# A change to a kernel

A Trainium2 kernel in raw Bass for eight cores. Each change is traced through the code before it is run; then its result is given, and at the end why.

## The inputs

From the reference program:

~~~python
D_MODEL = 2048
BATCH = 4
SEQ = 2048
DEPTH = 1
MLA_HEADS = 8
MLA_NOPE = 128
MLA_ROPE = 64
MLA_QK = MLA_NOPE + MLA_ROPE
MLA_V = 128
Q_LORA = 512
KV_LORA = 256
ROPE_THETA = 10000.0
Q_BLOCK = 128
ML_HEADS = 8
ML_DQK = 128
ML_DV = 128
ML_CONV = 4
ML_CHUNK = 64
F_BIAS_LO = 3.0
F_BIAS_HI = 6.0
MLA_W = MLA_HEADS * MLA_V
ML_W = ML_HEADS * ML_DV
N_GROUPS = 4
EXP_PER_GROUP = 8
N_EXPERTS = N_GROUPS * EXP_PER_GROUP
TOP_K = 2
D_FF_EXPERT = 512
EPS = 1e-6
IN_SIZES = (Q_LORA, KV_LORA, MLA_ROPE, 2 * ML_HEADS * ML_DQK, ML_HEADS * ML_DV, ML_W, ML_HEADS, ML_HEADS, D_MODEL, D_MODEL)
IN_COLS = Q_LORA + KV_LORA + MLA_ROPE + 2 * ML_HEADS * ML_DQK + ML_HEADS * ML_DV + ML_W + 2 * ML_HEADS + 2 * D_MODEL
def setup_inputs(seed: int = 0) -> dict:
    key = jax.random.key(seed)
    ks = jax.random.split(key, 32)
    L = DEPTH
    f32 = jnp.float32
    def nrm(k, shape, fan_in):
        return jax.random.normal(k, shape, f32) * (fan_in ** -0.5)
    def gain(k, shape):
        return 1.0 + 0.02 * jax.random.normal(k, shape, f32)
    def bias(k, shape, s=0.01):
        return s * jax.random.normal(k, shape, f32)
    f_bias = jnp.linspace(F_BIAS_LO, F_BIAS_HI, ML_HEADS, dtype=f32)
    b_mlstm_gates = jnp.stack([bias(ks[13], (L, ML_HEADS), 0.1), f_bias[None, :] + bias(ks[14], (L, ML_HEADS), 0.1)], axis=1)
    positions = jnp.arange(SEQ, dtype=jnp.int32)[None, :] + jax.random.randint(ks[2], (BATCH, 1), 0, 1024, dtype=jnp.int32)
    return {
        "x": jax.random.normal(ks[0], (BATCH, SEQ, D_MODEL), f32),
        "c": jax.random.normal(ks[1], (BATCH, D_MODEL), f32),
        "positions": positions,
        "w_ada": nrm(ks[3], (L, D_MODEL, 6 * D_MODEL), D_MODEL),
        "b_ada": bias(ks[4], (L, 6 * D_MODEL), 0.02),
        "norm_mix_g": gain(ks[5], (L, D_MODEL)),
        "w_in": nrm(ks[6], (L, D_MODEL, IN_COLS), D_MODEL),
        "q_a_norm_g": gain(ks[7], (L, Q_LORA)),
        "w_uq": nrm(ks[8], (L, Q_LORA, MLA_HEADS * MLA_QK), Q_LORA),
        "kv_a_norm_g": gain(ks[9], (L, KV_LORA)),
        "w_ukv": nrm(ks[10], (L, KV_LORA, MLA_HEADS * (MLA_NOPE + MLA_V)), KV_LORA),
        "q_norm_g": gain(ks[11], (L, MLA_QK)),
        "k_norm_g": gain(ks[12], (L, MLA_QK)),
        "conv_w": nrm(ks[15], (L, ML_CONV, 2 * ML_HEADS * ML_DQK), ML_CONV),
        "conv_b": bias(ks[16], (L, 2 * ML_HEADS * ML_DQK)),
        "b_mlstm_gates": b_mlstm_gates,
        "mlstm_norm_g": gain(ks[17], (L, ML_W)),
        "w_proj_a": nrm(ks[18], (L, MLA_W, D_MODEL), MLA_W),
        "w_proj_b": nrm(ks[19], (L, ML_W, D_MODEL), ML_W),
        "w_out": nrm(ks[20], (L, D_MODEL, D_MODEL), D_MODEL),
        "norm_ffn_g": gain(ks[21], (L, D_MODEL)),
        "w_group": nrm(ks[22], (L, D_MODEL, N_GROUPS), D_MODEL),
        "b_group": bias(ks[23], (L, N_GROUPS)),
        "w_router": nrm(ks[24], (L, D_MODEL, N_EXPERTS), D_MODEL),
        "b_router": bias(ks[25], (L, N_EXPERTS)),
        "w_gate_e": nrm(ks[26], (L, N_EXPERTS, D_MODEL, D_FF_EXPERT), D_MODEL),
        "w_up_e": nrm(ks[27], (L, N_EXPERTS, D_MODEL, D_FF_EXPERT), D_MODEL),
        "w_down_e": nrm(ks[28], (L, N_EXPERTS, D_FF_EXPERT, D_MODEL), D_FF_EXPERT),
    }
~~~

## The kernel

This version passes the check below. Parts that the changes do not touch are left out, as marked.

~~~python
import math
import numpy as np
from collections import Counter
from contextlib import ExitStack
import concourse.bass as bass
import concourse.mybir as mybir
from concourse.bass_utils import run_bass_kernel_spmd
from concourse.alu_op_type import AluOpType as ALU
dt = mybir.dt
AF = mybir.ActivationFunctionType
AX = mybir.AxisListType.X
F32 = dt.float32
BF16 = dt.bfloat16
I32 = dt.int32
D = 2048
S = 2048
NB = 4
T = 1024
KC = 16
H = 8
EPS = 1e-6
N_EXP = 32
CAP = 256
N_UNIT = 7
NBLK = 2 * N_EXP + 2 * N_UNIT
NOWHERE = 4095
DFF = 512
C_G, C_CQ, C_CKV, C_KPE, C_KPES, C_I = 0, 4096, 4608, 4864, 4928, 4992
# ... lines 29 to 35 left out
class Room:
    def __init__(self, big, end, top=0):
        self.big, self.end, self.top = big, end, top
    def get(self, n, dtype, parts=128, shape=None):
        at = self.top
        self.top = at + (n * SIZE[dtype] + 63) // 64 * 64
        assert self.top <= self.end, (self.top, self.end)
        v = self.big[0:parts, at // 2:(at + n * SIZE[dtype]) // 2]
        if dtype != BF16:
            v = v.bitcast(dtype)
        if shape is not None:
            names = " ".join("d%d" % i for i in range(len(shape)))
            v = v.rearrange("p (%s) -> p %s" % (names, names), **{"d%d" % i: int(s) for i, s in enumerate(shape)})
        return v
# ... lines 50 to 52 left out
def build(seen):
    nc = bass.Bass("TRN2", target_bir_lowering=False)
    def din(name, shape, d=F32):
# ... lines 56 to 58 left out
    cT_d = din("cT", [128, KC])
# ... lines 60 to 64 left out
    w_ada = din("w_ada", [24, 128, KC * 512])
    b_ada = din("b_ada", [1, 6 * D])
    w_in = din("w_in", [D, NCOL2])
    w_head = din("w_head", [H, 4, 128, KC * 128])
    w_pack = din("w_pack", [H, 128, 1536])
    w_pab = din("w_pab", [1024, 2 * D])
# ... lines 71 to 73 left out
    w_ge = din("w_gate_e", [N_EXP * 512, 2048])
    w_ue = din("w_up_e", [N_EXP * 512, 2048])
    w_de = din("w_down_e", [N_EXP * 512, 2048])
    rec_d = din("rec", [128, 64], I32)
    out_d = nc.dram_tensor("D_out", [T, D], F32, kind="ExternalOutput").ap()
    wb_d = [nc.dram_tensor("D_bf_" + k, [N_EXP * 128, 8192], BF16, kind="Internal").ap() for k in ("gate", "up", "down")]
    xs_d = nc.dram_tensor("D_xs", [T, D], BF16, kind="Internal").ap()
    slot_d = nc.dram_tensor("D_slot", [128 * NBLK, 4], I32, kind="Internal").ap()
    tab_d = nc.dram_tensor("D_tab", [3, H, T], F32, kind="Internal").ap()
    gt_d = nc.dram_tensor("D_gt", [1, 2 * D], F32, kind="Internal").ap()
    def kview(w, c0, c1):
        return w.rearrange("(kc p) n -> p kc n", p=128)[:, :, c0:c1]
    stack = ExitStack()
    with stack:
# ... lines 88 to 96 left out
        def I(name, *point, by=1):
            count[name] += by
            if point:
                assert (name, point) not in stood, (name, point)
                stood[name, point] = count[name]
            return sem(name), by
        def J(name, *point):
            return I(name, *point, by=16)
        def W(name, *point):
            return sem(name), (1 if seen is None else seen[name, point])
# ... lines 107 to 109 left out
        A = Room(big, SBUF_BYTES)
# ... lines 111 to 132 left out
        cond = A.get(KC, BF16)
        small = Room(big, A.top + 512, A.top)
        A.top += 512
        wgate = A.get(KC * 16, BF16, shape=[KC, 16])
        ada_top = A.top
        cT = A.get(KC, F32)
        wada = [A.get(KC * 512, BF16, shape=[KC, 512]) for _ in range(2)]
        rowb = [A.get(512, F32, parts=1) for _ in range(2)]
        badab = [A.get(512, F32, parts=1) for _ in range(2)]
        A.top = ada_top
        gsc_a = A.get(KC, F32)
        gsc_m = A.get(KC, F32)
        moe_top = A.top
        hT = A.get(KC * T, BF16, shape=[KC, T])
        base_top = A.top
        hmT = A.get(H * T, BF16, shape=[H, T])
        oaT = A.get(H * T, BF16, shape=[H, T])
        r1_top = A.top
        state = A.get(H * 256, F32, shape=[H, 256])
        state_b = A.get(H * 256, BF16, shape=[H, 256])
# ... lines 153 to 157 left out
        qhalo = A.get(H * 3, F32, shape=[H, 3])
        khalo = A.get(H * 3, F32, shape=[H, 3])
# ... lines 160 to 209 left out
        def ada_pe(pe):
# ... lines 211 to 215 left out
            for n in range(9):
                if n < 8:
                    b = take(pe)
                    pe.wait_ge(*W("wada%d" % (n % 2), n))
                    for kc in range(KC):
                        i = pe.matmul(bank(b, parts=1), cond[:, kc:kc + 1], wada[n % 2][:, kc, :], start=(kc == 0), stop=(kc == KC - 1))
# ... lines 222 to 235 left out
            if n >= 2:
                v.wait_ge(*W("pe_ada", "col", n - 2))
            v.tensor_tensor(rowb[n % 2], bank(pe_bank["ada", n], parts=1), badab[n % 2], ALU.add).then_inc(*I("v_ada", "row", n))
        def ada_end_dve(v):
            v.wait_ge(*W("pe_ada", "col", 7))
            v.tensor_copy(modT[:, 0:32], bank(MODPS)[:, 0:32]).then_inc(*I("v_ada", "modT"))
            v.wait_ge(*W("v_ada", "modT"))
            v.scalar_tensor_tensor(gsc_a, modT[:, 16:32], 1.0, smallp[:, SP_GMIX:SP_GMIX + 16], ALU.add, ALU.mult).then_inc(*I("v_ada", "end"))
        later_top = SBUF_BYTES - 4096 - 28672
        A.top = later_top
        wada_l = [x.rearrange("p h t -> p (h t)").rearrange("p (k n) -> p k n", n=512) for x in (oaT, hmT)] + [A.get(KC * 512, BF16, shape=[KC, 512])]
        rowb_l = [A.get(512, F32, parts=1) for _ in range(3)]
        badab_l = [A.get(512, F32, parts=1) for _ in range(3)]
        cosC = A.get(T, BF16, parts=64)
        sinC = A.get(T, BF16, parts=64)
        def later_pool(g, n):
            m = n % 3
            if n >= 11:
                later_gate_pool(g, n - 3)
            if n == 10:
                g.wait_ge(*W("pe_ada", "col", 7))
            g.dma_start(out=wada_l[m].rearrange("p (a k) n -> p a (k n)", a=4), in_=w_ada[n].rearrange("p (a n) -> p a n", a=4)).then_inc(*J("wadl%d" % m, n))
            g.dma_start(out=badab_l[m], in_=b_ada[0:1, n * 512:(n + 1) * 512]).then_inc(*J("badl%d" % m, n))
        def later_gate_pool(g, n):
            g.wait_ge(*W("v_adl", "row", n))
            if 8 <= n < 12 or 20 <= n < 24:
                gg = n - 8 if n < 12 else n - 16
                g.dma_start(out=gt_d[0:1, gg * 512:(gg + 1) * 512], in_=rowb_l[n % 3]).then_inc(*J("gt%d" % (n % 3), n))
        def later_end_pool(g):
            for n in (21, 22, 23):
                later_gate_pool(g, n)
        GATES = ("gt0", 21), ("gt1", 22), ("gt2", 23)
        def later_pe(pe, n):
            later_mm_pe(pe, n)
            later_col_pe(pe, n - 1)
        def later_dve(v, n):
            later_col_dve(v, n - 1)
            later_row_dve(v, n)
        def later_mm_pe(pe, n):
            b = take(pe)
            pe.wait_ge(*W("wadl%d" % (n % 3), n))
            for kc in range(KC):
                i = pe.matmul(bank(b, parts=1), cond[:, kc:kc + 1], wada_l[n % 3][:, kc, :], start=(kc == 0), stop=(kc == KC - 1))
            i.then_inc(*I("pe_adl", "mm", n))
            emptied[b] = ("v_adl", "row", n)
            pe_bank["adl", n] = b
        def later_col_pe(pe, n):
            if 12 <= n < 20:
                b = take(pe)
                pe.wait_ge(*W("v_adl", "row", n))
                for j in range(4):
                    i = pe.matmul(bank(b)[:, j:j + 1], rowb_l[n % 3][0:1, j * 128:(j + 1) * 128], ones_f[0:1, 0:1])
                i.then_inc(*I("pe_adl", "col", n))
                emptied[b] = ("v_adl", "col", n)
                pe_bank["adl", "col", n] = b
        def later_row_dve(v, n):
            v.wait_ge(*W("pe_adl", "mm", n))
            v.wait_ge(*W("badl%d" % (n % 3), n))
            if 12 <= n - 3 < 20:
                v.wait_ge(*W("pe_adl", "col", n - 3))
            elif n >= 11:
                v.wait_ge(*W("gt%d" % (n % 3), n - 3))
            v.tensor_tensor(rowb_l[n % 3], bank(pe_bank["adl", n], parts=1), badab_l[n % 3], ALU.add).then_inc(*I("v_adl", "row", n))
        def later_col_dve(v, n):
            if 12 <= n < 20:
                v.wait_ge(*W("pe_adl", "col", n))
                v.tensor_copy(modT[:, 4 * n:4 * n + 4], bank(pe_bank["adl", "col", n])[:, 0:4]).then_inc(*I("v_adl", "col", n))
# ... lines 303 to 309 stand in the diff
                src = (w_ge, w_ue, w_de)[k][e * 512:(e + 1) * 512, :]
                dst = wb_d[k][e * 128:(e + 1) * 128, :].rearrange("p (a n) -> (p a) n", a=4)
                g.dma_start(out=dst, in_=src).then_inc(*J("conv", i))
        def zeros_pool(g):
            g.memset(state, 0.0).then_inc(*I("g_init"))
            g.memset(state_b, 0.0).then_inc(*I("g_init"))
            g.memset(carry, 0.0).then_inc(*I("g_init", "zeros"))
            g.memset(tabs, NOWHERE).then_inc(*I("g_init", "nowhere"))
            g.wait_ge(*W("g_init", "nowhere"))
            g.dma_start(out=slot_d.rearrange("(p b) c -> p (b c)", p=128), in_=tabs.rearrange("p b c -> p (b c)")).then_inc(*J("nowhere", "all"))
        A.top = work_top
        posi = A.get(2 * T, I32, parts=64)
        ang = A.get(2 * T, F32, parts=64)
        ry = A.get(2 * T, F32, parts=64)
        rkf = A.get(2 * T, F32, parts=64)
        rki = A.get(2 * T, I32, parts=64)
        rwr = A.get(2 * T, F32, parts=64)
        rsf = A.get(2 * T, F32, parts=64)
        def rope_sp(sp):
            sp.dma_start(out=posi, in_=pos_d.to_broadcast([64, 2 * T])).then_inc(*J("posi", "all"))
        def rope_dve(v, part):
            if part == 0:
                v.wait_ge(*W("posi", "all"))
                v.tensor_copy(ang, posi).then_inc(*I("v_rope", "ang0"))
                v.wait_ge(*W("v_rope", "ang0"))
                v.tensor_scalar(ang, ang, invf[0:64, :], None, ALU.mult).then_inc(*I("v_rope", "ang"))
            for name, shift in ((("sin", 0.0),) if part == 0 else (("cos", math.pi / 2),)):
                if part:
                    v.wait_ge(*W("a_rope", "sin"))
                v.wait_ge(*W("v_rope", "ang"))
                v.tensor_scalar(ry, ang, shift, None, ALU.add).then_inc(*I("v_rope", name, 0))
                v.wait_ge(*W("v_rope", name, 0))
                v.tensor_scalar(rkf, ry, 1.0 / (2 * math.pi), None, ALU.mult).then_inc(*I("v_rope", name, 1))
                v.wait_ge(*W("v_rope", name, 1))
                v.tensor_copy(rki, rkf).then_inc(*I("v_rope", name, 2))
                v.wait_ge(*W("v_rope", name, 2))
                v.tensor_copy(rkf, rki).then_inc(*I("v_rope", name, 3))
                for k, c in enumerate((6.28125, 1.9350051879882812e-3, 3.0199160695e-7)):
                    v.wait_ge(*W("v_rope", name, 3 + k))
                    v.scalar_tensor_tensor(ry, rkf, -c, ry, ALU.mult, ALU.add).then_inc(*I("v_rope", name, 4 + k))
                v.wait_ge(*W("v_rope", name, 6))
                v.tensor_scalar(rwr, ry, math.pi, -2 * math.pi, ALU.is_gt, ALU.mult).then_inc(*I("v_rope", name, 7))
                v.wait_ge(*W("v_rope", name, 7))
                v.tensor_tensor(ry, ry, rwr, ALU.add).then_inc(*I("v_rope", name, 8))
                v.wait_ge(*W("v_rope", name, 8))
                v.tensor_scalar(rwr, ry, -math.pi, 2 * math.pi, ALU.is_lt, ALU.mult).then_inc(*I("v_rope", name, 9))
                v.wait_ge(*W("v_rope", name, 9))
                v.tensor_tensor(ry, ry, rwr, ALU.add).then_inc(*I("v_rope", name, 10))
                v.wait_ge(*W("v_rope", name, 10))
                v.tensor_scalar(ry, ry, 3.1415925, -3.1415925, ALU.min, ALU.max).then_inc(*I("v_rope", name, 11))
            if part == 1:
                v.tensor_scalar(sinC, rsf[:, 0:T], sgn[0:64, :], None, ALU.mult).then_inc(*I("v_rope"))
                v.tensor_scalar(sinO, rsf[:, T:2 * T], sgn[0:64, :], None, ALU.mult).then_inc(*I("v_rope", "end"))
        def rope_act(a):
            a.wait_ge(*W("v_rope", "sin", 11))
            a.activation(rsf, ry, AF.Sin).then_inc(*I("a_rope", "sin"))
            a.wait_ge(*W("v_rope", "cos", 11))
            a.activation(cosC, ry[:, 0:T], AF.Sin).then_inc(*I("a_rope"))
            a.activation(cosO, ry[:, T:2 * T], AF.Sin).then_inc(*I("a_rope", "end"))
        A.top = work_top
        nx = [A.get(D, F32) for _ in range(3)]
        nxs = [A.get(D, BF16) for _ in range(2)]
        norm_end = A.top
        nssq = [small.get(1, F32) for _ in range(2)]
        nrstd = [small.get(1, F32) for _ in range(2)]
        def norm_sp(sp, tag, src):
            for tb in range(8):
                if tb >= 3:
                    sp.wait_ge(*W("a_" + tag, "xs", tb - 3))
                sp.dma_start(out=nx[tb % 3], in_=src[tb * 128:(tb + 1) * 128, :]).then_inc(*J("nx%d" % (tb % 3), tag, tb))
# ... lines 380 to 393 left out
        def norm_pe(pe, tag, pieces):
            for tb in range(8):
                pe.wait_ge(*W("a_" + tag, "xs", tb))
                for half in range(2):
# ... lines 398 to 402 left out
                    emptied[b] = ("v_" + tag, "hT", tb, half)
# ... lines 404 to 406 left out
        def norm_dve(v, tag, pieces):
# ... lines 408 to 411 left out
            for tb in range(8):
                if tb + 1 < 8:
                    rstd(tb + 1)
                for half in range(2):
                    v.wait_ge(*W("pe_" + tag, "tr", tb, half))
                    pb = bank(pe_bank[tag, tb, half], BF16)
                    for j in range(8):
                        kc = half * 8 + j
                        i = v.tensor_scalar(hT[:, kc, tb * 128:(tb + 1) * 128], pb[:, j * 128:(j + 1) * 128],
                                            gsc_a[:, kc:kc + 1], sh_a[:, kc:kc + 1], ALU.mult, ALU.add)
                        i.then_inc(*I("v_" + tag, *(("hT", tb, half) if j == 7 else ())))
                if tb in pieces:
                    later_dve(v, pieces[tb])
        def fm(pe, b, w, m, rhs, t0, n, nk=KC, m0=0):
            for kc in range(nk):
                i = pe.matmul(bank(b)[0:m, 0:n], w[:, kc, m0:m0 + m], rhs[:, kc, t0:t0 + n], start=(kc == 0), stop=(kc == nk - 1))
            return i
# ... lines 429 to 446 left out
        def gate_pool(g, tag, t):
            g.dma_start(out=wgate, in_=kview(w_in, C_I, C_I + 16)).then_inc(*J("wg", tag))
        def gate_mm_pe(pe, tag, t):
            pe.wait_ge(*W("wg", tag))
            for tg in range(2):
                for k, m0 in (("i", 0), ("f", 8)):
                    b = take(pe)
                    fm(pe, b, wgate, 8, hT, tg * 512, 512, m0=m0).then_inc(*I("pe_" + tag, k, tg))
# ... lines 455 to 546 left out
        def kv_places():
            k = {"w": A.get(KC * 256, BF16, shape=[KC, 256]), "wpe": A.get(KC * 128, BF16, shape=[KC, 128])}
# ... lines 549 to 555 left out
        def kv_pool(g, tag, k):
            g.dma_start(out=k["w"], in_=kview(w_in, C_CKV, C_CKV + 256)).then_inc(*J("wkv", tag))
            g.dma_start(out=k["wpe"], in_=kview(w_in, C_KPE, C_KPE + 128)).then_inc(*J("wpe", tag))
        def kv_pe(pe, tag, k):
            pe.wait_ge(*W("wkv", tag))
            for tg in range(2):
                for c in range(2):
                    b = take(pe)
                    fm(pe, b, k["w"], 128, hT, tg * 512, 512, m0=c * 128).then_inc(*I("pe_" + tag, "ck", tg, c))
# ... lines 565 to 568 left out
                for n, m0 in ((1, 0), (2, 64)):
                    b = take(pe)
                    fm(pe, b, k["wpe"], 64, hT, tg * 512, 512, m0=m0).then_inc(*I("pe_" + tag, "p", tg, n))
# ... lines 572 to 639 left out
        def ctx_head_pe(pe, hh):
# ... lines 641 to 643 left out
            for tg in range(2):
                b = take(pe)
                fm(pe, b, wk, 128, hT, tg * 512, 512).then_inc(*I(P, "k", hh, tg))
# ... lines 647 to 649 left out
            fm(pe, b, wq, 128, hT, T - 3, 3).then_inc(*I(P, "pq", hh))
            emptied[b] = (VS, "qhalo", hh)
            pe_bank["mc", "pq", hh] = b
            for tg in range(2):
                b = take(pe)
                fm(pe, b, wv, 128, hT, tg * 512, 512).then_inc(*I(P, "v", hh, tg))
# ... lines 656 to 731 left out
        A.top = work_top
# ... lines 733 to 735 left out
        A.top = ctx_top
        ws_c = [A.get(3 * KC * 128, BF16, shape=[3, KC * 128]) for _ in range(2)]
        ctx_head_top = A.top
        A.top = max(ctx_head_top, norm_end)
        kv_c = kv_places()
        ws_c[0] = A.get(3 * KC * 128, BF16, shape=[3, KC * 128])
        assert A.top <= later_top
        A.top = ctx_head_top
        hp_c = ctx_head_places()
        assert A.top <= later_top
        A.top = work_top
# ... lines 747 to 750 left out
        A.top = max(A.top, norm_end)
        kv_o = kv_places()
        wcq = A.get(KC * 512, BF16, shape=[KC, 512])
# ... lines 754 to 756 left out
        gap_top = A.top
        ws_o = [A.get(KC * 128, BF16, shape=[KC, 128]) for _ in range(4)]
        pack = [A.get(1536, BF16)]
        ws_end = A.top
        A.top = own_top
# ... lines 762 to 779 left out
        assert A.top <= gap_top, (A.top, gap_top)
        A.top = ws_end
        rd = A.get(512, F32)
        qt2 = A.get(512, F32, parts=64)
        assert A.top <= SBUF_BYTES
# ... lines 785 to 795 left out
        def ctx_pool(g):
# ... lines 797 to 807 left out
            for hh in range(H):
                if hh + 1 < H:
# ... lines 810 to 814 left out
        def ctx_pe(pe):
            after(pe, ("consts_b", "all"))
            norm_pe(pe, "nc", CTX_PIECES)
            after(pe, ("v_nc", "hT", 7, 1))
# ... lines 819 to 821 left out
            for hh in range(H):
                ctx_head_pe(pe, hh)
                later_pe(pe, 13 + hh)
        def ctx_act(a):
# ... lines 826 to 831 left out
            for hh in range(H):
                ctx_head_act(a, hh)
        def ctx_dve(v):
            after(v, ("v_ada", "end"), ("v_rope", "end"))
            norm_dve(v, "nc", CTX_PIECES)
            after(v, ("a_nc", "xs", 7), ("pe_nc", "tr", 7, 1), ("v_nc", "hT", 7, 1))
# ... lines 838 to 842 left out
            for hh in range(H):
# ... lines 844 to 851 left out
        def own_pool(g):
# ... lines 853 to 856 left out
            g.dma_start(out=wcq, in_=kview(w_in, C_CQ, C_CQ + 512)).then_inc(*J("wcq", "all"))
# ... lines 858 to 862 left out
            experts_bf16_pool(g, 0, 5)
        def own_pe(pe):
            norm_pe(pe, "no", OWN_PIECES)
            after(pe, ("v_no", "hT", 7, 1))
# ... lines 867 to 870 left out
            for tg in range(2):
                for c in range(4):
                    b = take(pe)
                    fm(pe, b, wcq, 128, hT, tg * 512, 512, m0=c * 128).then_inc(*I("pe_cq", "cq", tg, c))
# ... lines 875 to 897 left out
                    a.copy(cq[:, c, :], pb).then_inc(*I("a_cq"))
                    a.activation(cqsq[:, c, :], pb, AF.Square).then_inc(*I("a_cq", "cq", tg, c))
                a.wait_ge(*W("pe_cq", "ss", tg))
                a.activation(cqr, bank(pe_bank["cq", "ss", tg]), AF.Ln, bias=C_EPS, scale=1.0 / 512).then_inc(*I("a_cq", "ln", tg))
                a.wait_ge(*W("a_cq", "ln", tg))
                a.activation(cqr, cqr, AF.Exp, scale=-0.5).then_inc(*I("a_cq", "r", tg))
        def own_dve(v):
            after(v, ("pe_mc", "u", 7, 7), ("v_mc", "st", 7, 7), ("a_mc", "sb", 7))
            norm_dve(v, "no", OWN_PIECES)
            after(v, ("a_no", "xs", 7), ("pe_no", "tr", 7, 1), ("v_no", "hT", 7, 1), ("v_gc", "gates"), ("pe_adl", "mm", 23))
            gate_dve(v, "go", tab_o, True)
            kv_dve(v, "ko", kv_o, T)
            gate_tr_dve(v, "go", tab_o, True)
            for tg in range(2):
                v.wait_ge(*W("a_cq", "r", tg))
                for c in range(4):
                    v.scalar_tensor_tensor(cqnT[:, c, tg * 512:(tg + 1) * 512], cq[:, c, :], smallp[:, SP_GQA + c:SP_GQA + c + 1],
                                           cqr, ALU.mult, ALU.mult).then_inc(*I("v_cq", "cqn", tg, c))
        TURNS = "tmtmtmtmttmttm" + "tttm" * 9 + "ttttt"
        def in_turns(mlstm, attention):
            for hh in range(H):
                for who in TURNS:
                    next(mlstm if who == "m" else attention)
        m_banks, t_banks = [0, 1, 2, 3], [4, 5, 6, 7]
        def bank_of(pe, banks, keep=False):
            b = next(x for x in banks if x not in held)
            banks.remove(b)
            banks.append(b)
            if keep:
                held.add(b)
            if b in emptied:
                pe.wait_ge(*W(*emptied[b]))
            return b
        def give_back(banks, b, user):
            held.discard(b)
            banks.remove(b)
            banks.append(b)
            emptied[b] = user
        OWN_DONE = (("a_go", "emt"), ("v_go", "gates"), ("pe_go", "uT"), ("v_ko", "pss", 1), ("pe_ko", "pss", 1), ("v_cq", "cqn", 1, 3),
                    ("pe_cq", "ss", 1), ("tab", "emt"))
        def head_w_pool(g, hh, i):
            if hh:
                g.wait_ge(*W("pe_mo", "kvqo"[i], hh - 1, 1))
            g.dma_start(out=ws_o[i].rearrange("p k n -> p (k n)"), in_=w_head[hh, i]).then_inc(*J("who%d" % i, hh))
        def head_pack_pool(g, hh):
            if hh >= 2:
                g.wait_ge(*W("pe_at", "v", hh - 2, 3))
            g.dma_start(out=pack[hh % 2], in_=w_pack[hh]).then_inc(*J("pack%d" % (hh % 2), hh))
        def heads_sp(sp):
            after(sp, *OWN_DONE)
            for hh in range(H):
                for k, n, last in (("a", 1, ("v_mo", "Qa")), ("U", 0, ("v_mo", "Wx")), ("emt", 2, ("v_mo", "dm"))):
                    if hh:
                        sp.wait_ge(*W(*last, hh - 1, 1))
                    sp.dma_start(out=hp_o[k], in_=tab_d[n, hh:hh + 1, :].to_broadcast([128, T])).then_inc(*J("bc_" + k, hh))
        def heads_pool(g):
            after(g, *OWN_DONE)
            head_pack_pool(g, 1)
            n = 0
            for hh in range(H):
                if hh:
                    g.wait_ge(*W("v_mo", "convk", hh - 1))
                    g.wait_ge(*W("v_mo", "convq", hh - 1))
                g.tensor_copy(hp_o["kpre"][:, 0:3], khalo[:, hh, :]).then_inc(*I("g_mo"))
                g.tensor_copy(hp_o["qpre"][:, 0:3], qhalo[:, hh, :]).then_inc(*I("g_mo", "halo", hh))
                if hh + 1 < H:
                    for i in range(4):
# ... lines 965 to 971 stand in the diff
                        if jd >= 0:
                            x = pT[n % 4][:, jd * 128:jd * 128 + 128]
                            g.wait_ge(*W("a_at", "p", hh, tg, i))
                            g.tensor_tensor(x, x, maskA, ALU.mult).then_inc(*I("g_at", "p", hh, tg, i))
                        n += 1
        def mlstm_pe(pe):
            P, AS, VS, p = "pe_mo", "a_mo", "v_mo", hp_o
            for hh in range(H):
                for i, k in enumerate("kvqo"):
                    pe.wait_ge(*W("who%d" % i, hh))
                    for tg in range(2):
                        b = bank_of(pe, m_banks)
                        fm(pe, b, ws_o[i], 128, hT, tg * 512, 512).then_inc(*I(P, k, hh, tg))
                        emptied[b] = (AS, k, hh, tg)
                        pe_bank["mo", k, hh, tg] = b
                    yield
                for k, src, ready, user in (("trk", "KT", (VS, "KT"), (VS, "Kg")), ("trv", "VT", (AS, "v1"), (AS, "V"))):
                    b = bank_of(pe, m_banks)
                    pe.wait_ge(*W(*ready, hh))
                    for c in range(8):
                        i = pe.transpose(bank(b, BF16)[:, c * 128:(c + 1) * 128], p[src][:, c * 128:(c + 1) * 128], ident_b)
                    i.then_inc(*I(P, k, hh))
                    emptied[b] = user + (hh,)
                    pe_bank["mo", k, hh] = b
                yield
                hb = db = None
                for c in range(8):
                    cs = slice(c * 128, (c + 1) * 128)
                    js = slice(c % 4 * 128, (c % 4 + 1) * 128)
                    tg = c // 4
                    if c % 4 == 0:
                        hb, db = bank_of(pe, m_banks, True), bank_of(pe, m_banks, True)
                        pe_bank["mo", "hb", hh, tg], pe_bank["mo", "db", hh, tg] = hb, db
                    b = bank_of(pe, m_banks)
                    if c == 0:
                        pe.wait_ge(*W(VS, "QT", hh))
                    pe.matmul(bank(b)[:, 0:128], p["KT"][:, cs], p["QT"][:, cs]).then_inc(*I(P, "s", hh, c))
                    emptied[b] = (VS, "sm", hh, c)
                    pe_bank["mo", "s", hh, c] = b
                    b = bank_of(pe, m_banks)
                    if c == 0:
                        pe.wait_ge(*W(VS, "Kg", hh))
                        pe.wait_ge(*W(AS, "V", hh))
                    pe.matmul(bank(b)[:, 0:128], p["Kg"][:, c, :], p["V"][:, c, :])
                    pe.matmul(bank(b)[:, 128:256], p["Kg"][:, c, :], ones_b).then_inc(*I(P, "u", hh, c))
                    emptied[b] = (VS, "st", hh, c)
                    pe_bank["mo", "u", hh, c] = b
                    yield
                    pe.wait_ge(*W(VS, "sm", hh, c))
                    if c:
                        pe.wait_ge(*W(AS, "sb", hh, c - 1))
                    else:
                        pe.wait_ge(*W(VS, "Qa", hh, 1))
                    sm = p["Sm"][c % 2]
                    pe.matmul(bank(hb)[:, js], p["V"][:, c, :], sm, start=True, stop=False)
                    pe.matmul(bank(hb)[:, js], state_b[:, hh, 0:128], p["QaT"][:, cs], start=False, stop=True)
                    pe.matmul(bank(db)[:, js], ones_b, sm, start=True, stop=False)
                    pe.matmul(bank(db)[:, js], state_b[:, hh, 128:256], p["QaT"][:, cs], start=False, stop=True).then_inc(*I(P, "hd", hh, c))
                    if c % 4 == 3:
                        give_back(m_banks, hb, (VS, "num", hh, tg))
                        give_back(m_banks, db, (AS, "abs", hh, tg))
                    if c in (5, 7):
                        if c == 7:
                            yield
                        tg = 0 if c == 5 else 1
                        b = bank_of(pe, m_banks)
                        pe.wait_ge(*W(AS, "sq", hh, tg))
# ... lines 1039 to 1042 left out
        def sigmoid_act(a, AS, dst, tmp, src, name):
            a.activation(tmp, src, AF.Exp, scale=-1.0).then_inc(*I(AS, *name, 0))
# ... lines 1045 to 1048 left out
        def mlstm_act(a):
            P, AS, VS, p, t = "pe_mo", "a_mo", "v_mo", hp_o, tab_o
            for hh in range(H):
# ... lines 1052 to 1130 left out
        def mlstm_dve(v):
            P, AS, VS, p, t = "pe_mo", "a_mo", "v_mo", hp_o, tab_o
            for hh in range(H):
# ... lines 1134 to 1217 left out
        def attention_pe(pe):
            n = 0
            for hh in range(H):
                w1, w2, w3 = wuq[hh % 2], wuqs[hh % 2], wukv[hh % 2]
                def queries(tg):
                    sl = slice(tg * 512, (tg + 1) * 512)
                    b = bank_of(pe, t_banks)
                    fm(pe, b, w1, 128, cqnT, tg * 512, 512, nk=4).then_inc(*I("pe_at", "qn", hh, tg))
# ... lines 1226 to 1228 left out
                    fm(pe, b, w1, 64, cqnT, tg * 512, 512, nk=4, m0=128).then_inc(*I("pe_at", "qr", hh, tg))
# ... lines 1230 to 1244 left out
                def keys(kg):
                    b = bank_of(pe, t_banks)
                    fm(pe, b, w3, 128, ckvnT, kg * 512, 512, nk=2).then_inc(*I("pe_at", "k", hh, kg))
# ... lines 1248 to 1320 left out
        order = [(hh, tg, i) for hh in range(H) for tg in range(2) for i in range(len(KBS[tg]))]
        def attention_act(a):
            n = 0
            for hh in range(H):
# ... lines 1325 to 1373 left out
                    for i in range(len(KBS[tg]) + 2):
                        if i < len(KBS[tg]):
                            kb = KBS[tg][i]
                            cs = slice(max(0, kb - 8 - 4 * tg) * 128, 512)
                            a.wait_ge(*W("pe_at", "s", hh, tg, i))
                            if n >= 4:
                                h4, t4, i4 = order[n - 4]
                                a.wait_ge(*W("pe_at", "o", h4, t4, i4))
                            a.activation(pT[n % 4][:, cs], bank(pe_bank["s", hh, tg, i])[:, cs], AF.Exp, scale=rk[:, kb:kb + 1]).then_inc(*I("a_at", "p", hh, tg, i))
                            n += 1
                        if i == len(KBS[tg]) + 1:
                            nb, db = pe_bank["nd", hh, tg]
                            a.wait_ge(*W("pe_at", "o", hh, tg, len(KBS[tg]) - 1))
                            if hh or tg:
                                a.wait_ge(*W("v_at", "oa", *((hh, 0) if tg else (hh - 1, 1))))
                            a.activation(rd, bank(db), AF.Ln).then_inc(*I("a_at", "lnd", hh, tg))
                            a.wait_ge(*W("a_at", "lnd", hh, tg))
                            a.activation(rd, rd, AF.Exp, scale=-1.0).then_inc(*I("a_at", "rd", hh, tg))
                        yield
        def attention_dve(v):
            for hh in range(H):
                def queries(tg):
                    sl = slice(tg * 512, (tg + 1) * 512)
                    if hh or tg:
                        v.wait_ge(*W("v_at", "q", *((hh, 0) if tg else (hh - 1, 1))))
                    v.wait_ge(*W("a_at", "sqr", hh, tg))
                    v.scalar_tensor_tensor(qt1, bank(pe_bank["qr", hh, tg])[0:64, :], smallp[0:64, SP_GQR:SP_GQR + 1], cosO[:, sl], ALU.mult, ALU.mult).then_inc(*I("v_at", "t1", hh, tg))
                    v.wait_ge(*W("pe_at", "qs", hh, tg))
                    v.scalar_tensor_tensor(qt2, bank(pe_bank["qs", hh, tg])[0:64, :], smallp[0:64, SP_GQRS:SP_GQRS + 1], sinO[:, sl], ALU.mult, ALU.mult).then_inc(*I("v_at", "t2", hh, tg))
                    v.wait_ge(*W("v_at", "t2", hh, tg))
                    v.tensor_tensor(qt1, qt1, qt2, ALU.add).then_inc(*I("v_at", "t", hh, tg))
                def query_norms(tg):
                    sl = slice(tg * 512, (tg + 1) * 512)
                    v.wait_ge(*W("a_at", "r", hh, tg))
                    if hh:
                        v.wait_ge(*W("pe_at", "s", hh - 1, 1, 15))
                    v.scalar_tensor_tensor(qnT[:, sl], bank(pe_bank["qn", hh, tg]), smallp[:, SP_GQN:SP_GQN + 1], qr_, ALU.mult, ALU.mult).then_inc(*I("v_at", "qn", hh, tg))
                    v.wait_ge(*W("v_at", "t", hh, tg))
                    v.tensor_tensor(qrT[:, sl], qt1, qr_[0:64, :], ALU.mult).then_inc(*I("v_at", "q", hh, tg))
                for tg in range(2):
                    queries(tg)
                    yield
                    query_norms(tg)
                    yield
                for kg in range(4):
                    if kg == 3:
                        v.wait_ge(*W("pe_at", "kss", hh, 3))
                        if hh:
                            v.wait_ge(*W("a_at", "p", hh - 1, 1, 15))
                        v.tensor_tensor(rk, bank(pe_bank["kss", hh])[:, 0:16], kss_pe, ALU.add).then_inc(*I("v_at", "kss", hh))
                    yield
                for tg in range(2):
                    for i in range(len(KBS[tg]) + 2):
                        if i == len(KBS[tg]) + 1:
                            nb, db = pe_bank["nd", hh, tg]
                            v.wait_ge(*W("a_at", "rd", hh, tg))
                            v.tensor_tensor(oaT[:, hh, tg * 512:(tg + 1) * 512], bank(nb), rd, ALU.mult).then_inc(*I("v_at", "oa", hh, tg))
                        yield
        def heads_pe(pe):
            after(pe, *OWN_DONE)
            in_turns(mlstm_pe(pe), attention_pe(pe))
        def heads_act(a):
            after(a, *OWN_DONE)
            in_turns(mlstm_act(a), attention_act(a))
        def heads_dve(v):
            after(v, *OWN_DONE)
            in_turns(mlstm_dve(v), attention_dve(v))
# ... lines 1441 to 1446 stand in the diff
        wgb = [A.get(KC * 256, BF16, shape=[KC, 256]) for _ in range(2)]
        wpb = [A.get(8 * 256, BF16, shape=[8, 256]) for _ in range(2)]
        wout_top = A.top
        wout = [A.get(KC * 512, BF16, shape=[KC, 512]) for _ in range(3)]
# ... lines 1451 to 1471 stand in the diff
                pe.wait_ge(*W("wgb%d" % (c % 2), c))
                pe.wait_ge(*W("wpb%d" % (c % 2), c))
# ... lines 1474 to 1484 stand in the diff
            after(a, ("v_at", "oa", 7, 1), ("pe_at", "o", 7, 1, 15), ("v_mo", "hm", 7, 1))
            for c in range(KC):
                for tg in range(2):
                    for n, k in enumerate("ab"):
                        a.wait_ge(*W("pe_pr", "g" + k, c, tg))
                        if c:
                            a.wait_ge(*W("v_pr", "m" + k, c - 1, tg))
                        a.activation(psg[tg][n], bank(pe_bank["pr", "g" + k, c, tg]), AF.Sigmoid).then_inc(*I("a_pr", "g" + k, c, tg))
        def proj_dve(v):
            later_end_dve(v)
            after(v, ("v_at", "oa", 7, 1), ("pe_at", "o", 7, 1, 15), ("a_at", "rd", 7, 1), ("v_mo", "hm", 7, 1))
            for c in range(KC):
                for tg in range(2):
                    if c:
                        v.wait_ge(*W("v_pr", "mix", c - 1, tg))
                    for n, k in enumerate("ab"):
                        v.wait_ge(*W("pe_pr", k, c, tg))
                        v.wait_ge(*W("a_pr", "g" + k, c, tg))
                        v.tensor_tensor(pm[tg][n], bank(pe_bank["pr", k, c, tg]), psg[tg][n], ALU.mult).then_inc(*I("v_pr", "m" + k, c, tg))
                    v.wait_ge(*W("v_pr", "mb", c, tg))
                    v.tensor_tensor(mixT[:, c, tg * 512:(tg + 1) * 512], pm[tg][0], pm[tg][1], ALU.add).then_inc(*I("v_pr", "mix", c, tg))
        A.top = pw_top
        wrt = A.get(KC * 36, BF16, shape=[KC, 36])
        brt = A.get(36, F32)
        junk2 = A.get(D, BF16)
        ssq2 = A.get(1, F32)
        rstd2 = A.get(1, F32)
        lg = A.get(8 * 36, F32, shape=[8, 36])
        route_top = A.top
        A2 = Room(big, r1_top, base_top)
        gt_a_bc = A2.get(D, F32)
        xb = [A2.get(D, F32) for _ in range(2)]
        xs2 = [A2.get(D, BF16) for _ in range(2)]
        def wout_pool(g):
            after(g, ("pe_pr", "b", 15, 1), ("v_pr", "mix", 15, 1), ("a_pr", "gb", 15, 1))
            wout_w_pool(g, 3)
            g.dma_start(out=wrt, in_=w_rt.rearrange("(kc p) n -> p kc n", p=128)).then_inc(*J("wrt", "all"))
        def wout_sp(sp):
            after(sp, ("pe_pr", "b", 15, 1), ("v_pr", "mix", 15, 1), ("a_pr", "gb", 15, 1))
            after(sp, *GATES)
            sp.dma_start(out=gt_a_bc, in_=gt_d[0:1, 0:D].to_broadcast([128, D])).then_inc(*J("gta", "all"))
            sp.dma_start(out=brt, in_=b_rt.to_broadcast([128, 36])).then_inc(*J("brt", "all"))
            for tb in range(9):
                if tb < 8:
                    if tb >= 2:
                        sp.wait_ge(*W("a_wo", "xs", tb - 2))
                        sp.wait_ge(*W("xmid%d" % (tb % 2), tb - 2))
                    sp.dma_start(out=xb[tb % 2], in_=x_own[tb * 128:(tb + 1) * 128, :]).then_inc(*J("xb%d" % (tb % 2), tb))
                if tb > 0:
                    m = tb - 1
                    sp.wait_ge(*W("v_wo", "x", m, 3))
                    sp.dma_start(out=out_d[m * 128:(m + 1) * 128, :], in_=xb[m % 2]).then_inc(*J("xmid%d" % (m % 2), m))
                    sp.wait_ge(*W("a_wo", "xs", m))
                    sp.dma_start(out=xs_d[m * 128:(m + 1) * 128, :], in_=xs2[m % 2]).then_inc(*J("xsd%d" % (m % 2), m))
        def wout_pe(pe):
            after(pe, ("v_pr", "mix", 15, 1))
            def stage_a(tb):
                for n in range(4):
                    if tb == 0:
                        pe.wait_ge(*W("wout%d" % n, "all"))
                    b = take(pe)
                    for kc in range(KC):
                        i = pe.matmul(bank(b), mixT[:, kc, tb * 128:(tb + 1) * 128], wout[n][:, kc, :], start=(kc == 0), stop=(kc == KC - 1))
                    i.then_inc(*I("pe_wo", "o", tb, n))
                    emptied[b] = ("v_wo", "x", tb, n)
                    pe_bank["wo", tb, n] = b
            stage_a(0)
            for tb in range(8):
# ... lines 1553 to 1555 left out
                for half in range(2):
# ... lines 1557 to 1561 left out
                    emptied[b] = ("v_wo", "hT", tb, half)
# ... lines 1563 to 1566 left out
                pe.wait_ge(*W("v_wo", "hT", tb, 1))
                for kc in range(KC):
                    i = pe.matmul(bank(b)[:, 0:36], hT[:, kc, tb * 128:(tb + 1) * 128], wrt[:, kc, :], start=(kc == 0), stop=(kc == KC - 1))
# ... lines 1570 to 1572 left out
        def wout_act(a):
            after(a, ("pe_pr", "b", 15, 1), ("v_pr", "mix", 15, 1))
# ... lines 1575 to 1586 left out
        def wout_dve(v):
            after(v, ("pe_pr", "b", 15, 1), ("v_pr", "mix", 15, 1), ("gta", "all"), ("brt", "all"))
# ... lines 1589 to 1600 left out
            for tb in range(8):
# ... lines 1602 to 1605 left out
                for half in range(2):
                    v.wait_ge(*W("pe_wo", "tr", tb, half))
                    pb = bank(pe_bank["wo", "tr", tb, half], BF16)
                    for j in range(8):
                        kc = half * 8 + j
                        i = v.tensor_scalar(hT[:, kc, tb * 128:(tb + 1) * 128], pb[:, j * 128:(j + 1) * 128],
                                            gsc_m[:, kc:kc + 1], sh_m[:, kc:kc + 1], ALU.mult, ALU.add)
                        i.then_inc(*I(vs, *(("hT", tb, half) if j == 7 else ())))
                v.wait_ge(*W("pe_wo", "lg", tb))
                v.tensor_tensor(lg[:, tb, :], bank(pe_bank["wo", "lg", tb])[:, 0:36], brt, ALU.add).then_inc(*I(vs, "lg", tb))
        A.top = route_top
# ... lines 1617 to 1622 left out
        assert A.top <= wout_top
# ... lines 1624 to 1639 left out
        def route_dve(v):
# ... lines 1641 to 1652 left out
                v.tensor_reduce(top, key, AX, ALU.max).then_inc(*I(vs, name, "top"))
# ... lines 1654 to 1713 left out
            v.tensor_scalar(r["ublk"], r["ublk"], 2.0, float(2 * N_EXP - 2), ALU.mult, ALU.add).then_inc(*I(vs, "ublk"))
# ... lines 1715 to 1761 left out
        for e in range(N_EXP):
# ... lines 1763 to 1766 left out
        A.top = moe_top
        gt_m_bc = A.get(D, F32)
        xg = [[A.get(D, BF16) for _ in range(2)] for _ in range(2)]
        xgT = [A.get(KC * CAP, BF16, shape=[KC, CAP]) for _ in range(2)]
        sg = [A.get(4 * CAP, BF16, shape=[4, CAP]) for _ in range(2)]
        yb = [[A.get(D, F32) for _ in range(2)]]
        assert A.top <= r1_top
        NR = 7
        A.top = r1_top
        ring = [A.get(8192, BF16) for _ in range(3)]
        assert A.top <= pw_top
        A.top = wout_top
        ring += [A.get(8192, BF16) for _ in range(3)]
        yb.append([A.get(D, F32)])
        assert A.top <= SBUF_BYTES
        A.top = pw_top
        yb[1].append(A.get(D, F32))
        ring.append(A.get(8192, BF16))
        assert A.top <= wout_top
        KIND = "gud"
        def place(s, blk):
            k, n = steps[s]
            return 2 * n + blk if k == "e" else 2 * N_EXP + 2 * n + blk
        def weights_pool(g, i):
# ... lines 1791 to 1798 left out
            if k == "e" and 3 * at + n in EARLY:
# ... lines 1800 to 1827 left out
        def moe_begin_pool(g):
            for k, n in (("w", N_EXP * 512 - 1), ("x", T - 1)):
                bound[k] = g.alloc_register("bound_" + k)
                g.reg_mov(bound[k], n)
            after(g, ("pe_wo", "o", 7, 3), ("conv", EARLY[-1]))
# ... lines 1833 to 1866 left out
        def moe_pe(pe):
            tokens_pe(pe, 0)
            for s in range(NS):
                for n, k in enumerate("gu"):
# ... lines 1871 to 1875 left out
                    for j in range(2):
                        b = take(pe)
                        for h in range(2):
                            for kc in range(KC):
                                fc = 2 * j + h
                                i = pe.matmul(bank(b)[:, h * CAP:(h + 1) * CAP], w[:, kc, fc * 128:(fc + 1) * 128], xgT[s % 2][:, kc, :], start=(kc == 0), stop=(kc == KC - 1))
# ... lines 1882 to 2061 left out
def kernel(**inp):
# ... lines 2063 to 2089 left out
    wi = np.asarray(inp["w_in"], f32)[0]
# ... lines 2091 to 2095 left out
    assert w_in2.shape == (D, NCOL2)
    wpa = np.asarray(inp["w_proj_a"], f32)[0]
    wpb_ = np.asarray(inp["w_proj_b"], f32)[0]
    w_pab = np.ascontiguousarray(np.concatenate(
# ... lines 2100 to 2109 left out
    shared = {
# ... lines 2111 to 2113 left out
        "D_w_pab": w_pab, "D_w_out": np.asarray(inp["w_out"], f32)[0],
# ... lines 2115 to 2136 left out
~~~

## The check

Each version is built for the chip and then run in the instruction-level simulator with its race detector on. The run must end, and the outputs must be finite and agree with the reference within bounds. A version can fail by a data race, a semaphore race, a deadlock, NaN or inf, wrong values, a read of memory that it has not written, or a refusal by the build. The simulator fills memory that was never written with NaN and refuses most reads of bytes that still belong to an earlier tile. The race detector takes semaphore waits and drains, with what follows from them, as order. Queue order serves between TensorE's matmuls and transposes, except in the row-tile case below; on another engine it does not order a compute instruction's write after an earlier compute instruction's read, whatever the distance. It also counts as data races, when nothing orders them, two engines on one PSUM bank and 32-partition quadrant, reads included; two matmuls from different row tiles of one tiling mode into one bank and quadrant; and two Pool instructions in which different Q7 cores both read or both write the same 16 partitions, the cores being counted from each operand's start partition. A wait on an engine's compute instruction covers its earlier compute instructions. Most reads of SBUF or PSUM bytes last written under another tensor's name are refused, padding included.

## Change 1, to the kernel above

~~~diff
--- before.py
+++ after.py
@@ -303,7 +303,7 @@
         def later_end_dve(v):
             v.wait_ge(*W("v_adl", "col", 19))
             v.scalar_tensor_tensor(gsc_m, modT[:, 64:80], 1.0, smallp[:, SP_GFFN:SP_GFFN + 16], ALU.add, ALU.mult).then_inc(*I("v_adl", "end"))
-        EARLY = [i for i in range(3 * N_EXP) if i % 2]
+        EARLY = [i for i in range(3 * N_EXP) if i % 2][:46]
         def experts_bf16_pool(g, first, n):
             for i in EARLY[first:first + n]:
                 e, k = divmod(i, 3)
@@ -965,7 +965,9 @@
                         head_w_pool(g, hh + 1, i)
                 if hh and hh + 1 < H:
                     head_pack_pool(g, hh + 1)
-                experts_bf16_pool(g, 5 + 5 * hh, 5 if hh + 1 < H else 4)
+                if hh + 1 == H:
+                    proj_first_pool(g)
+                experts_bf16_pool(g, 5 + 5 * hh, 5 if hh + 1 < H else 2)
                 for tg in range(2):
                     for i, kb in enumerate(KBS[tg]):
                         jd = kb - 8 - 4 * tg
@@ -1441,6 +1443,11 @@
         A.top = r1_top
         mixT = A.get(KC * T, BF16, shape=[KC, T])
         mix_top = A.top
+        first_top = gap_top
+        A.top = first_top
+        wfirst = A.get(KC * 256, BF16, shape=[KC, 256]), A.get(8 * 256, BF16, shape=[8, 256])
+        assert A.top <= first_top + 4 * KC * 256
+        A.top = mix_top
         psg = [[A.get(512, F32) for _ in range(2)] for _ in range(2)]
         pm = [[A.get(512, F32) for _ in range(2)] for _ in range(2)]
         pw_top = A.top
@@ -1451,21 +1458,26 @@
         A.top = mix_top
         wout.append(A.get(KC * 512, BF16, shape=[KC, 512]))
         assert A.top <= pw_top
+        wgb_of = [wfirst[0] if c == 0 else wgb[c % 2] for c in range(KC)]
+        wpb_of = [wfirst[1] if c == 0 else wpb[c % 2] for c in range(KC)]
         def proj_w_pool(g, c):
-            if c >= 2:
+            if c >= 3:
                 g.wait_ge(*W("pe_pr", "b", c - 2, 1))
-            g.dma_start(out=wgb[c % 2], in_=kview(w_in, C_G + c * 256, C_G + (c + 1) * 256)).then_inc(*J("wgb%d" % (c % 2), c))
-            g.dma_start(out=wpb[c % 2], in_=kview(w_pab, c * 256, (c + 1) * 256)).then_inc(*J("wpb%d" % (c % 2), c))
+            g.dma_start(out=wgb_of[c], in_=kview(w_in, C_G + c * 256, C_G + (c + 1) * 256)).then_inc(*J("wgb%d" % (c % 2), c))
+            g.dma_start(out=wpb_of[c], in_=kview(w_pab, c * 256, (c + 1) * 256)).then_inc(*J("wpb%d" % (c % 2), c))
+        def proj_first_pool(g):
+            g.wait_ge(*W("pe_mo", "o", H - 1, 1))
+            proj_w_pool(g, 0)
         def wout_w_pool(g, n):
             g.dma_start(out=wout[n], in_=kview(w_out, n * 512, (n + 1) * 512)).then_inc(*J("wout%d" % n, "all"))
         def proj_pool(g):
             after(g, ("v_at", "oa", 7, 1), ("pe_at", "o", 7, 1, 15), ("a_at", "rd", 7, 1), ("v_mo", "hm", 7, 1), ("a_mo", "r", 7, 1))
-            for c in range(KC):
+            for c in range(1, KC):
                 proj_w_pool(g, c)
                 if c in (2, 4, 6):
                     wout_w_pool(g, c // 2 - 1)
                 if c >= 8 and c % 2 == 0:
-                    experts_bf16_pool(g, 44 + (c - 8) // 2, 1)
+                    experts_bf16_pool(g, 42 + (c - 8) // 2, 1)
         def proj_pe(pe):
             after(pe, ("v_at", "oa", 7, 1), ("v_mo", "hm", 7, 1))
             for c in range(KC):
@@ -1474,11 +1486,11 @@
                 for tg in range(2):
                     for k, m0, src in (("a", 0, oaT), ("b", 128, hmT)):
                         b = take(pe)
-                        fm(pe, b, wgb[c % 2], 128, hT, tg * 512, 512, m0=m0).then_inc(*I("pe_pr", "g" + k, c, tg))
+                        fm(pe, b, wgb_of[c], 128, hT, tg * 512, 512, m0=m0).then_inc(*I("pe_pr", "g" + k, c, tg))
                         emptied[b] = ("a_pr", "g" + k, c, tg)
                         pe_bank["pr", "g" + k, c, tg] = b
                         b = take(pe)
-                        fm(pe, b, wpb[c % 2], 128, src, tg * 512, 512, nk=8, m0=m0).then_inc(*I("pe_pr", k, c, tg))
+                        fm(pe, b, wpb_of[c], 128, src, tg * 512, 512, nk=8, m0=m0).then_inc(*I("pe_pr", k, c, tg))
                         emptied[b] = ("v_pr", "m" + k, c, tg)
                         pe_bank["pr", k, c, tg] = b
         def proj_act(a):
~~~

### Trace

1. The diff, hunk by hunk.
 - Hunk 1: `EARLY` is cut to its first 46 entries, which touches the `conv` counts.
 - Hunk 2: at `hh == 7` Pool calls `proj_first_pool`, and that head's conversions fall from 4 to 2.
 - Hunk 3: two SBUF views `wfirst` are placed at `gap_top`, and `A.top` returns to `mix_top`.
 - Hunk 4: the `wgb_of`/`wpb_of` lists are added. The wait in `proj_w_pool` starts at c=3 instead of c=2. Projection 0 is loaded early and the Pool loop starts at c=1. The tail conversion index becomes 42. The semaphores touched are `wgb0/1` and `wpb0/1`.
 - Hunk 5: the matmuls in `proj_pe` read through the lists.

2. Conversion counts. There are 48 odd numbers below 96, and the slice keeps 1..91. `own_pool` takes 0..4. Heads 0..6 take 5 each, giving 5..39. Head 7 takes `EARLY[40:42]`. The projection takes 42, 43, 44, 45 at c = 8, 10, 12, 14. All 46 are issued once, in order. `("conv", EARLY[-1])` is then the point for 91, which is the final total of 46 x 16, so this wait needs every conversion. Entries 93 and 95 belong to e=31 with k=0 and k=2. They now fail the test `3 * at + n in EARLY`, as even entries already do. Even entries include every k (0, 4, 2), so the other branch serves each kind. Its lines are left out, and nothing printed is against it.

3. Space of `wfirst`. `KC * 256` BF16 is 8192 bytes and `8 * 256` BF16 is 4096, together 12288. The assert allows 4 x 16 x 256 = 16384. That is exactly `ws_o`, four tiles of 4096 bytes. So `wfirst[0]` lies on `ws_o[0]` and `ws_o[1]`, and `wfirst[1]` lies on `ws_o[2]`. `A.top = mix_top` restores the later layout, and the assert holds.

4. Does the early load overwrite weights still in use? `proj_first_pool` waits for `W("pe_mo", "o", H - 1, 1)`. In `mlstm_pe` the order is k, v, q, o with tg 0 then 1, so o/7/1 is the last reader of any `ws_o` tile. The Trainium skill's TensorE page states that matmuls start and complete in program order, so the wait covers k, v and q as well. The earlier DMAs into `ws_o` were waited for by PE through `who%d`. No conflict here.

5. Can that Pool wait close a cycle? Pool blocks before its head-7 `maskA` multiplies. `TURNS` begins `tmtmtmtm`, so o/7/1 is in the fourth m turn, after four t turns. `attention_dve` shows those four t turns are the two query groups with two yields each; keys come next and scores after. No head-7 mask is needed before o. The halo copies for head 7 precede the new call. The weights `who0..3` and the pack for head 7 were issued during head 6. Head-6 masks were also issued earlier. No cycle shows in the printed lines.

6. Semaphore order on `wgb0`. The DMAs that increment it, in issue order, are c=0 (value 16), c=2 (32), c=4 (48) and so on. `proj_pe` waits `W("wgb%d" % (c % 2), c)`, which for c=0 is `wgb0 >= 16`. Question: can an increment of the c=2 load arrive before that wait is met?

7. Pool trips by hand. In head 7 it issues c=0 into `wfirst`, with `wgb0` and `wpb0` going to 16, and does not wait for that DMA. Next come conversions, masks and `after(g, ("v_at", "oa", 7, 1), ...)`. Then c=1: `if c >= 3` is false, so no wait, with `wgb1` and `wpb1` to 16. Then c=2: again no wait, with `wgb0` and `wpb0` to 32. At c=3 it waits for `pe_pr b 1 1`; at c=4 for `pe_pr b 2 1`, and so on.

8. What orders the c=2 load after PE's wait on c=0? Formerly it was `W("pe_pr", "b", 0, 1)`, which PE signals after passing `wgb0 >= 16`. That wait is gone. The events named in `after` are attention and mLSTM results; none of them follows from `wgb0`, because only `proj_pe` waits on it. PE's own `after` names oa and hm, so PE's wait and Pool's c=2 issue run side by side.

9. Does the queue order the two DMAs? The Trainium skill's DMA page says DMAs through the same engine are not ordered in completion, and that two DMAs in flight sharing one semaphore can let a wait pass before the first has landed. Each DMA posts 16 separate +1 increments, so `wgb0 >= 16` can be met by some from c=0 and some from c=2. `wpb0` has the same fault. The separate buffers protect the bytes of `wgb[0]`, not the count. The suspicion stands: a wait that different increments can meet.

10. Later trips. c=3 shares `wgb1` with c=1 and waits for `pe_pr b 1 1`, which follows PE's wait on c=1. c=4 waits for `pe_pr b 2 1`. From there each pair is ordered, so the fault is confined to c=0 against c=2, once per semaphore pair.

11. Other memory around `wfirst`. Loading `wgb[0]` at c=2 overwrites nothing that c=0 reads if the ranges are disjoint. `wout_top` is `r1_top` + 32768 + 16384 + 24576 = `r1_top` + 73728. `gap_top` lies above at least `state`, `state_b`, the norm buffers, the printed part of `kv_o` and `wcq`, which sum to at least that much, so `wgb` and `wpb` are below it. `wout[0]`, now loaded at c=2 without a wait on projection 0, covers the next 16384 bytes. Whether `gap_top` clears them depends on left-out lines, so a data race there is only possible. `wout[1]` follows the wait at c=4, which covers c=0's matmuls.

12. The operands in hunk 5 are SBUF BF16 with the same shapes as before, and `m0` of 0 or 128 fits 256 columns. c=0 bytes are written under the `wfirst` views before use, apart from the fault in step 9.

13. Weighing. The conversion counts, space, `ws_o` reuse and Pool wait close. The unordered increments on `wgb0` and `wpb0` hold on every schedule as a missing order, even if in practice c=0 lands long before. The possible overlap with `wout[0]` ranks below. The forecast is a semaphore race at the PE waits for projection 0.

Verdict before the run: it fails with a semaphore race (chance of passing: 6 in 100).

### Result

The version failed with a semaphore race.

~~~text
SemaphoreRace: Pool (I-25897) increments semaphore 156:wgb0 from 16 to 32 and is not ordered after PE (I-6933)'s wait for it >= 16, which can be met by Pool (I-25870) (incremented it to 16) and also by this update: on hardware the wait may pass after either.
~~~

## Trying a fix

Step 9 found this fault, with step 8's missing order: wgb0 goes to 16 by projection 0's load (I-25870) and to 32 by projection 2's (I-25897), unordered after PE's wait (I-6933). wpb0 shares it. Projection 0 needs counts that no unordered load increments. Step 11's open wout[0] overlap gets its wait back.

~~~diff
--- before.py
+++ after.py
@@ -1461,9 +1461,11 @@
         wgb_of = [wfirst[0] if c == 0 else wgb[c % 2] for c in range(KC)]
         wpb_of = [wfirst[1] if c == 0 else wpb[c % 2] for c in range(KC)]
+        wgb_in = [("who0", "first") if c == 0 else ("wgb%d" % (c % 2), c) for c in range(KC)]
+        wpb_in = [("who2", "first") if c == 0 else ("wpb%d" % (c % 2), c) for c in range(KC)]
         def proj_w_pool(g, c):
             if c >= 3:
                 g.wait_ge(*W("pe_pr", "b", c - 2, 1))
-            g.dma_start(out=wgb_of[c], in_=kview(w_in, C_G + c * 256, C_G + (c + 1) * 256)).then_inc(*J("wgb%d" % (c % 2), c))
-            g.dma_start(out=wpb_of[c], in_=kview(w_pab, c * 256, (c + 1) * 256)).then_inc(*J("wpb%d" % (c % 2), c))
+            g.dma_start(out=wgb_of[c], in_=kview(w_in, C_G + c * 256, C_G + (c + 1) * 256)).then_inc(*J(*wgb_in[c]))
+            g.dma_start(out=wpb_of[c], in_=kview(w_pab, c * 256, (c + 1) * 256)).then_inc(*J(*wpb_in[c]))
         def proj_first_pool(g):
             g.wait_ge(*W("pe_mo", "o", H - 1, 1))
@@ -1475,4 +1477,6 @@
             for c in range(1, KC):
                 proj_w_pool(g, c)
+                if c == 2:
+                    g.wait_ge(*W("pe_pr", "b", 0, 1))
                 if c in (2, 4, 6):
                     wout_w_pool(g, c // 2 - 1)
@@ -1482,6 +1486,6 @@
             after(pe, ("v_at", "oa", 7, 1), ("v_mo", "hm", 7, 1))
             for c in range(KC):
-                pe.wait_ge(*W("wgb%d" % (c % 2), c))
-                pe.wait_ge(*W("wpb%d" % (c % 2), c))
+                pe.wait_ge(*W(*wgb_in[c]))
+                pe.wait_ge(*W(*wpb_in[c]))
                 for tg in range(2):
                     for k, m0, src in (("a", 0, oaT), ("b", 128, hmT)):
~~~

Projection 0 now counts on who0 and who2, idle after head 7. Pool's wait for pe_mo o 7 1 follows PE's last waits on both, and nothing increments them later, so 144 has one meaning. No semaphore is added, and the point "first" collides with no head number. The added wait needs only projection 0, already issued, so it closes no cycle. What remains is an overlap or another fault resting on left-out lines, judged unlikely. Chance of passing: 88 in 100.

The patched version passed the check.

The pass confirms that moving projection 0's counts to `who0` and `who2` cures the fault and keeps both early loads; no chip run was made. The added `pe_pr` b 0 1 wait before `wout[0]` is a precaution resting on left-out lines. It may be more order than needed. It gives up any overlap of that load with projection 0.

## Why change 1 failed

The Trainium skill's DMA page supplies the ground of the rule: DMAs in flight that share a semaphore can fill each other's count. When a `>=` wait counts a DMA's increment, an increment that the wait does not count must be ordered after the wait, or after the increments that it does count. Before the change `W("pe_pr", "b", 0, 1)` gave that order, though it was written to protect a buffer.

A chip is exposed too: PE could read `wfirst` before it lands. How often is not run.

The trace in hindsight. The forecast was right. Steps 6 to 9 decided it and hold.

Step 11 left `wout[0]` against `wfirst` open because lines are left out. The patched version puts a wait on projection 0 before that load, so its pass does not settle whether the two overlap. Step 2's other branch also rested on left-out lines; the pass covers it in the simulator. Step 13's "in practice c=0 lands long before" is a guess, not run.

To carry over. When a prefetch gets its own buffer and a reuse wait is dropped as unneeded, check whether that wait also ordered a DMA semaphore still shared with the next load; if so, order the next load's increment after the consumer's wait or after the early load's own increments, or count the early load on a semaphore where every other increment is already ordered.
